# A change to a kernel

A Trainium2 kernel in raw Bass. Each change is traced through the code before it is run; then its result is given, and at the end why.

## The inputs

From the reference program:

~~~python
D_MODEL = 1024
BATCH = 1
SEQ = 256
DEPTH = 2
CHUNK = 128
EPS = 1e-6
A_GROUPS = 4
A_GROUP_DIM = 128
A_WIDTH = A_GROUPS * A_GROUP_DIM
B_HEADS = 4
B_KEY_DIM = 64
B_VAL_DIM = 128
B_QK_WIDTH = B_HEADS * B_KEY_DIM
B_V_WIDTH = B_HEADS * B_VAL_DIM
B_GATE_RANK = 16
B_GATE_NORMALIZER = 16.0
EVEN_SPLITS = (A_WIDTH, A_WIDTH, B_QK_WIDTH, B_QK_WIDTH, B_GATE_RANK, B_V_WIDTH, B_V_WIDTH)
EVEN_IN = sum(EVEN_SPLITS)
EVEN_MIX_WIDTH = A_WIDTH + B_V_WIDTH
C_HEADS = 16
C_HEAD_DIM = 64
C_WIDTH = C_HEADS * C_HEAD_DIM
ODD_SPLITS = (C_WIDTH, C_WIDTH, C_WIDTH, C_WIDTH, C_HEADS)
ODD_IN = sum(ODD_SPLITS)
D_FF_DENSE = 2816
N_EXPERTS = 8
TOP_K = 2
D_FF_EXPERT = 3584
N_EVEN = (DEPTH + 1) // 2
N_ODD = DEPTH // 2
GRID_W = 64
CTX_LEN = 256
ROPE_THETA = 10000.0
Q_BLOCK = 128
MLA_HEADS = 4
MLA_Q_RANK = 256
MLA_KV_RANK = 128
MLA_NOPE = 64
MLA_ROPE = 32
MLA_V = 64
DIFF_HEADS = 4
DIFF_QK = 32
DIFF_V = 2 * DIFF_QK
GQA_HEADS = 8
GQA_KV_HEADS = 2
GQA_DIM = 64
def setup_inputs(seed=0):
    out = dict(first_inputs(seed))
    for name, value in second_inputs(seed + 1).items():
        if name != "x":
            out[name + "_2"] = value
    return out
def setup_inputs(seed=0):
    import zlib
    import numpy as np
    out = dict(_drawn_inputs(seed))
    spreads = {}
    factors = {'even_ln_b': 3.379,
     'odd_q_g': 4.427,
     'odd_k_g': 4.613,
     'g_attn_pre_2': 2.837,
     'g_mla_q_2': 8.0,
     'g_mla_kv_2': 6.627,
     'lambda_q2_2': 4.157,
     'lambda_k2_2': 7.056,
     'g_diff_sub_2': 12.034,
     'g_gqa_q_2': 8.0,
     'g_gqa_k_2': 8.0,
     'g_ffn_post_2': 2.896,
     'lambda_q1_2': 4.005,
     'lambda_k1_2': 8.0}
    for name, (base, spread) in spreads.items():
        noise = np.random.default_rng([zlib.crc32(name.encode()), seed]).standard_normal(out[name].shape)
        drawn = base * np.exp(spread * noise) if base else spread * noise
        out[name] = __import__('jax').numpy.asarray(drawn.astype(out[name].dtype))
    for name, factor in factors.items():
        out[name] = (out[name] * factor).astype(out[name].dtype)
    return out
~~~

## The kernel

This version passes the check below. Parts that the changes do not touch are left out, as marked.

~~~python
from contextlib import ExitStack
import numpy as np
import concourse.bass as bass
from concourse import mybir
ALU = mybir.AluOpType
ACT = mybir.ActivationFunctionType
AX = mybir.AxisListType
F32 = mybir.dt.float32
F32R = mybir.dt.float32r
U32 = mybir.dt.uint32
I32 = mybir.dt.int32
P = 128
D = 1024
KT = D // P
# ... lines 15 to 21 left out
C_HEADS = 16
FF = 2816
FF_STEPS = FF // P
N_EXP, FF_EXP = 8, 3584
WIDE = 512
GROUPS = FF_EXP // WIDE
EXP_PACKS = 12 * GROUPS
# ... lines 29 to 34 left out
RING = 6
AHEAD = 5
N_EVEN_IN, N_ODD_IN, N_IN, N_IN_KV, N_ADA = 21, 33, 17, 9, 48
# ... lines 38 to 52 left out
    for _ in ("context", "latents"):
# ... lines 54 to 94 left out
def build(nc, w_packs, vecs, mats, x_t, ctx_t, w_s_t, b_s_row, ln_g_row, ln_b_row, gate_up, out_t):
    with ExitStack() as stack:
# ... lines 97 to 99 left out
        def ev(name):
            if name not in made:
                made[name] = stack.enter_context(nc.semaphore(name))
            return made[name]
# ... lines 104 to 110 left out
        tmp = sb("tmp", [P, KT, T])
        sq = sb("sq", [P, KT, T])
# ... lines 113 to 118 left out
        logit, sg, prod = (logit_sg[:, n * 2 * T:(n + 1) * 2 * T].rearrange("p (a t) -> p a t", t=T) for n in range(3))
# ... lines 120 to 131 left out
        def V(name, j=None):
            a, n = VEC[name]
            return vec[:, a:a + n] if j is None else vec[:, a + j:a + j + 1]
        def M(name):
            a, n = MAT[name]
            return mat[:, a:a + n]
        at = [0]
        def part(*shape, start=None):
            if start is not None:
                at[0] = start
            n = int(np.prod(shape))
            a = arena[:, at[0]:at[0] + n]
            at[0] += n
            assert at[0] <= 11264
            if len(shape) == 2:
                a = a.rearrange("p (a b) -> p a b", b=shape[1])
            if len(shape) == 3:
                a = a.rearrange("p (a b c) -> p a b c", b=shape[1], c=shape[2])
            return a
        cond_hi, cond_lo = (h[:].rearrange("p k t -> p (k t)")[:, 0:KT * P].rearrange("p (k m) -> p k m", m=P)
                            for h in (h_hi, h_lo))
        U = part(4, T, start=0)
# ... lines 154 to 158 left out
        OG = part(4, T)
# ... lines 160 to 172 left out
        GLR = logit[:, 0, :]
        OQ = part(8, T, start=0)
        OK = part(8, T)
        OV = part(2, D)
        OO = part(8, T)
# ... lines 178 to 183 stand in the diff
        GATE = part(2, N_EXP + 1)
        SLOT = part(2, N_EXP + 1)
        SEL = part(2, N_EXP)
        GATE2 = part(2, N_EXP)
# ... lines 188 to 203 left out
        psum = [stack.enter_context(nc.psum_tensor(f"bank{b}", [P, 512], F32)) for b in range(8)]
# ... lines 205 to 214 left out
        SCORE_BANKS = (0, 1, 4, 5)
# ... lines 216 to 256 left out
        ROPED = [("rot_gqa", "cos_gqa", "sin_gqa", P, QG[:, 0:2, :]),
# ... lines 258 to 265 left out
        def _(sp):
# ... lines 267 to 269 left out
            def load(first, c, it, slot, wait):
# ... lines 271 to 303 left out
        def _(pe):
# ... lines 305 to 307 left out
            wide = [0]
# ... lines 309 to 315 left out
            def linear():
                s = pos[0] % RING
                pe.wait_ge(lo_done, pos[0] + 1)
                if lin[0] >= 2:
                    pe.wait_ge(ev("lin_read"), lin[0] - 1)
                b = 4 + lin[0] % 2
                for k in range(KT):
                    input_tile(k)
                    ins = mm3(half(b, 0), h_hi[:, k, :], h_lo[:, k, :], k == 0, k == KT - 1, s, slice(k * P, (k + 1) * P))
                ins.then_inc(pack_used, 1)
                pos[0] += 1
                lin[0] += 1
# ... lines 328 to 340 left out
            def lin_all_read():
                pe.wait_ge(ev("lin_read"), lin[0])
                if wide[0]:
                    pe.wait_ge(ev("wide_read"), wide[0])
# ... lines 345 to 374 left out
            def ffn(steps):
# ... lines 376 to 388 left out
                def down(s, par, p, first=False, last=False):
# ... lines 390 to 392 left out
                    for m in range(KT):
                        ins = mm3(half(m // 2, m % 2), f_hi[:, par[0], :], f_lo[:, par[0], :],
                                  first and m % 2 == 0, last, slot, slice(m * P, (m + 1) * P), check=True)
# ... lines 396 to 400 left out
                down(0, (0, 4), base + 4, first=True)
# ... lines 402 to 409 left out
            def attention(kind):
# ... lines 411 to 413 left out
                pe.wait_ge(ev("qk_ready"), seen.next(ev("qk_ready")))
                def scores(u):
                    i, c = units[u]
                    hd, n = heads[i], n_keys(c) * P
                    if u >= 4:
                        pe.wait_ge(ev("exp_done"), seen.now(ev("exp_done")) + u - 3)
                    out = psum[SCORE_BANKS[u % 4]][:, 0:n]
                    if kind == "odd":
# ... lines 422 to 428 stand in the diff
                        pe.matmul(out, hd["q"](c), hd["keys"](n), start=True, stop=True).then_inc(ev("scores_done"), 1)
                def turn(u):
                    i, c = units[u]
                    pe.wait_ge(ev("prob_ready"), seen.now(ev("prob_ready")) + u + 1)
                    if u >= 2:
                        pe.wait_ge(ev("prob_t_ready"), seen.now(ev("prob_t_ready")) + u - 1)
                    for s in range(n_keys(c)):
                        ins = pe.transpose(psum[2 + u % 2][:, s * P:(s + 1) * P], PROBS[u % 4][:, s * P:(s + 1) * P], M("ident"))
                    ins.then_inc(ev("turned"), 1)
                def values(i):
                    hd = heads[i]
                    bank, row, w = hd["out"]
# ... lines 441 to 446 left out
                    for s in range(ns):
                        c0 = 0 if n_keys(0) > s else 1
                        ins = pe.matmul(psum[bank][row:row + 64, w * T + c0 * P:(w + 1) * T], hd["v"](s), pt[:, s, c0 * P:T],
# ... lines 450 to 453 left out
                for u in range(len(units)):
                    if u + 3 < len(units):
                        scores(u + 3)
                    turn(u)
# ... lines 458 to 464 left out
            def sparse_experts(base):
# ... lines 466 to 476 left out
                def turn(g):
                    pe.wait_ge(ev("m_prod"), g + 1)
                    for j in range(4):
                        ins = pe.transpose(psum[4][:, j * P:(j + 1) * P], PROD_WIDE[:, j * P:(j + 1) * P], M("ident"))
                    ins.then_inc(ev("m_turned"), 1)
# ... lines 482 to 504 left out
                for t in range(2):
                    for k in range(KT):
                        ins = pe.transpose(psum[2 * t + k // 4][:, (k % 4) * P:(k % 4 + 1) * P], tmp[:, k, t * P:(t + 1) * P],
                                           M("ident"))
# ... lines 509 to 511 left out
                with pe.Fori(0, N_EXP) as e:
                    p = e * EXP_PACKS + base
                    g = e * GROUPS
# ... lines 515 to 521 left out
                    turn(g)
                    up(1, p + (group_at(1) + 4), at + 4)
                    down(g, p + (group_at(1) + 8), at + 8, True, False)
                    for t in range(2):
                        pe.transpose(psum[7][:, t * P:(t + 1) * P], CHOICE[:, t, :], M("ident"))
# ... lines 527 to 529 left out
                    with pe.Fori(0, GROUPS - 2) as i:
                        at = base + group_at(2)
                        p2 = e * EXP_PACKS + i * 12 + at
                        g2 = e * GROUPS + i
                        ups(g2 + 2, p2, at)
# ... lines 535 to 542 stand in the diff
                for t in range(2):
                    ins = pe.transpose(psum[7][0:N_EXP, t * P:(t + 1) * P], GATE[:, t, 0:N_EXP], M("ident"))
                ins.then_inc(ev("gates_turned"), 1)
                pe.wait_ge(ev("gt_ready"), 1)
                for e in range(N_EXP):
                    ins = pe.matmul(half(e // 2, e % 2), M("pick")[0:N_EXP, e * P:(e + 1) * P], GT[0:N_EXP, :], start=True, stop=True)
                ins.then_inc(ev("gates_spread"), 1)
                def up(bank, p, at):
                    for q in range(4):
                        pe.wait_ge(lo_done, p + (q + 1))
                        for t in range(2):
                            k = 2 * q + t
                            for j in range(4):
                                ins = mm3(half(bank + j // 2, j % 2), h_hi[:, k, :], h_lo[:, k, :], k == 0 and j % 2 == 0,
# ... lines 557 to 562 left out
                def down(g, p, at, first=False, last=False):
                    for q in range(4):
# ... lines 565 to 567 left out
                        for m in range(KT):
                            ins = mm3(half(m // 2, m % 2), f_hi[:, q % 2, :], f_lo[:, q % 2, :], first and q == 0 and m % 2 == 0,
                                      last and q == 3, (at + q) % RING, slice(m * P, (m + 1) * P), check=True)
                        ins.then_inc(pack_used, 1)
                with pe.Fori(0, N_EXP) as e:
                    p = e * EXP_PACKS + base
                    g = e * GROUPS
# ... lines 575 to 616 left out
            pe.matmul(psum[6][:, 0:4], M("ones")[0:32, :], small[0:32, 0:4], start=True, stop=True).then_inc(ev("lam_sum"), 1)
# ... lines 618 to 639 left out
            for t in range(2):
                ins = pe.transpose(psum[7][:, t * P:(t + 1) * P], KD[:, t, :], M("ident"))
# ... lines 642 to 665 left out
                        ins = pe.matmul(o, ST[r:r + 64, h // 2, :], QI[r:r + 64, h // 2, :], start=False, stop=True)
            ins.then_inc(ev("gla_out"), 1)
            pe.wait_ge(ev("squares"), seen.next(ev("squares")))
            for b in range(2):
# ... lines 670 to 675 stand in the diff
            ffn(FF_STEPS)
            norm_sum()
            input_comes()
            def head_sums(squares, tiles):
                pe.wait_ge(ev("lin_read"), tiles)
                for k in range(8):
                    ins = pe.matmul(half(k // 2, k % 2), M("block64"), squares[:, k, :], start=True, stop=True)
                ins.then_inc(ev("sum_ready"), 1)
            lin_base = lin[0]
            for _ in range(11):
                linear()
            head_sums(sq, lin_base + 9)
            for _ in range(6):
                linear()
            linear_tokens(6)
            pe.wait_ge(ev("q_scaled"), 1)
# ... lines 692 to 697 stand in the diff
            input_comes()
            out_linears(True)
            input_comes()
            linear()
            lin_all_read()
            pe.wait_ge(ev("logits_ready"), 1)
            for t in range(2):
                ins = pe.transpose(psum[7][:, t * 8:t * 8 + 8], RLT[0:N_EXP, t * P:(t + 1) * P], M("ident")[0:N_EXP, 0:N_EXP])
            ins.then_inc(ev("logits_turned"), 1)
            pe.wait_ge(ev("chosen"), 1)
            pe.matmul(psum[7][:, 0:N_EXP], M("mask01"), SEL[:, 0, :], start=True, stop=True)
            pe.matmul(psum[7][:, 8:8 + N_EXP], M("ones"), SEL[:, 0, :], start=True, stop=False)
            pe.matmul(psum[7][:, 8:8 + N_EXP], M("mask01"), SEL[:, 1, :], start=False, stop=True)
            for t in range(2):
                ins = pe.matmul(psum[7][:, 16:16 + N_EXP], M("ones"), SEL[:, t, :], start=t == 0, stop=t == 1)
# ... lines 713 to 722 left out
            for l in range(2):
                for stream in ("context", "latents"):
# ... lines 725 to 729 left out
                    for _ in range(n_normed + 1):
                        linear()
# ... lines 732 to 744 left out
                    def rotate(n):
                        rot, _, _, rows, x = ROPED[n]
# ... lines 747 to 795 left out
                    pe.matmul(psum[0][:, :], M("block64"), sq[:, 0:2, :], start=True, stop=True).then_inc(ev("sum_ready"), 1)
# ... lines 797 to 806 left out
        def _(act):
# ... lines 808 to 811 left out
            def A(out, in_, func, **kw):
                return act.activation(out, in_, func, **kw)
            def step(ins):
                steps[0] += 1
                ins.then_inc(ev("act_step"), 1)
            def settle():
                act.wait_ge(ev("act_step"), steps[0])
            def wait(name, n=1):
                act.wait_ge(ev(name), seen.next(ev(name), n))
            def split_at(p, slot, turn, reuse):
                act.wait_ge(raw_in[slot], 16 * turn + 16)
# ... lines 823 to 825 left out
                A(w_hi[:, slot, :], raw[:, slot, :], ACT.Copy).then_inc(hi_done, 1)
# ... lines 827 to 843 left out
            def fm(out, func=ACT.Copy, **kw):
                b = lin_wait()
                A(out, half(b, 0), func, **kw).then_inc(ev("lin_read"), 1)
            def fm_squared(m):
                b = lin_wait()
                A(ZR[:, m, :], half(b, 0), ACT.Copy)
                A(sq[:, m, :], half(b, 0), ACT.Square).then_inc(ev("lin_read"), 1)
            def tokens_wide(bank, outs, func=ACT.Copy):
                for _ in range(4):
# ... lines 853 to 855 left out
                for tk in range(2):
                    for out, cols in outs:
                        ins = A(out[:, tk, :], psum[bank + tk][:, cols], func)
                    ins.then_inc(ev("wide_read"), 1)
                nwide[0] += 2
            def rsqrt_of(out, in_, scale, bias, sem):
                step(A(out, in_, ACT.Ln, scale=scale, bias=bias))
                settle()
# ... lines 864 to 871 left out
            def norm(shift=None):
                wait("sum_ready")
                rsqrt_of(rs2[:, nrs[0] % 2, :], half(6, 0), 1.0 / D, V("eps"), ev("rs_ready"))
                nrs[0] += 1
                if shift is not None:
# ... lines 877 to 884 stand in the diff
                for _ in range(n):
                    split_to(2 * N_ADA + nlin_pos[0] + AHEAD)
                    nlin_pos[0] += 1
                    nlin[0] += 1
            def ffn(n_steps):
                base = nffn[0]
                first = 2 * N_ADA + nlin_pos[0]
                split_to(first + AHEAD)
                p0 = nsplit[0]
                def one(s, par, off, it):
                    act.wait_ge(pack_used, first + 2 if isinstance(s, int) and s == 0 else s * 3 + (first + 1))
# ... lines 896 to 917 left out
            def attention(kind):
                heads, n_keys = heads_and_keys(kind)
                for u in range(2 * len(heads) + 2):
                    if u < 2 * len(heads):
                        n = n_keys(u % 2) * P
                        wait("max_ready")
                        src = logit[:, u % 2, 0:n] if kind == "odd" else psum[SCORE_BANKS[u % 4]][:, 0:n]
# ... lines 925 to 937 left out
            def experts(sparse):
# ... lines 939 to 941 left out
                def split(n, e, i=None):
                    while Ahead.n < n:
                        c = base + Ahead.n
                        p, turn = e * EXP_PACKS + c, e * (EXP_PACKS // RING) + c // RING
                        if i is not None:
                            p, turn = i * 12 + p, i * (12 // RING) + turn
# ... lines 948 to 957 left out
                def high(g):
                    if sparse:
                        act.wait_ge(ev("m_turned"), g + 1)
                        A(F_HI, psum[4][:, :].rearrange("p (j s) -> p j s", s=P), ACT.Copy).then_inc(ev("m_f_hi"), 1)
                def gathered(n):
                    act.wait_ge(ev("m_gathered"), n + 1)
                    for c in range(2):
                        ins = A(X_HI[:, 4 * c:4 * c + 4, :], psum[5 + c][:, :].rearrange("p (k s) -> p k s", s=P), ACT.Copy)
                    ins.then_inc(ev("m_x_hi"), 1)
                if sparse:
                    act.wait_ge(ev("m_h_turned"), 1)
                    for c in range(2):
                        ins = A(HT[:, 0, c * 512:(c + 1) * 512], psum[c][:, :], ACT.Copy)
                    ins.then_inc(ev("m_h_t0"), 1)
                    gathered(0)
                with act.Fori(0, N_EXP) as e:
                    Ahead.n = AHEAD
                    for n in (0, 1):
                        at = group_at(n)
                        split(at + 4 + AHEAD, e)
                        silu(e * GROUPS + n, e * EXP_PACKS + (base + at))
                        if n:
                            high(e * GROUPS)
                        split(at + 8 + AHEAD, e)
                    split(group_at(2) + AHEAD, e)
                    if sparse:
                        act.wait_ge(ev("m_choice_turned"), e + 1)
                        A(choice_t[:], half(7, 0), ACT.Copy)
                        A(SLOT_GATE, psum[7][:, T:T + 1], ACT.Copy).then_inc(ev("m_choice_t"), 1)
                    with act.Fori(0, GROUPS - 2) as i:
                        at = group_at(2)
                        split(at + 4 + AHEAD, e, i)
                        silu(e * GROUPS + i + 2, e * EXP_PACKS + i * 12 + (base + at))
                        high(e * GROUPS + i + 1)
# ... lines 992 to 999 stand in the diff
                        act.wait_ge(ev("m_choice_t"), e + 2)
                        for c in range(2):
                            ins = A(Y_HI[:, 4 * c:4 * c + 4, :], psum[2 + c][:, :].rearrange("p (k s) -> p k s", s=P), ACT.Copy,
# ... lines 1003 to 1005 left out
            A(cond_s[:].rearrange("p k s -> p (k s)"), V("cond"), ACT.Silu).then_inc(ev("cond_silu"), 1)
            split_to(RING)
            def ada_row(g, j):
# ... lines 1009 to 1011 left out
                A(ada_rows[0:2, j, :], psum[4 + j][0:2, :], ACT.Copy).then_inc(ev("ada_row"), 1)
# ... lines 1013 to 1026 left out
            norm(lambda k: V("zero"))
# ... lines 1028 to 1033 left out
            for t in range(2):
                A(GX[:, t, :], half(6, t), ACT.Identity, bias=V("gate_bias", t)).then_inc(ev("gx_ready"), 1)
            tokens_wide(0, [(VB, slice(0, 512))])
            wait("abs_ready")
            step(A(QQ, QQ, ACT.Exp))
            settle()
            A(QQ, QQ, ACT.Ln, bias=V("one")).then_inc(ev("softplus_ready"), 1)
# ... lines 1041 to 1047 left out
            step(A(small[:, 16:18], small[:, 16:18], ACT.Ln, bias=V("eps")))
            settle()
            A(small[:, 16:18], small[:, 16:18], ACT.Exp, scale=-0.5).then_inc(ev("rstd_ready"), 1)
            for t in range(4):
# ... lines 1052 to 1072 stand in the diff
            ndown[0] += 1
            squares(lat, parts=True)
            norm(lambda k: V("zero"))
            fm(OF)
            def with_square(out, square):
                b = lin_wait()
                A(out, half(b, 0), ACT.Copy)
                A(square, half(b, 0), ACT.Square).then_inc(ev("lin_read"), 1)
            def head_roots(r, scale, bias):
                wait("sum_ready")
                for b in range(4):
                    step(A(r[:, 2 * b:2 * b + 2, :], psum[b][:, :].rearrange("p (a t) -> p a t", a=2), ACT.Ln,
                           scale=scale, bias=V(bias)))
                settle()
# ... lines 1087 to 1089 left out
            for t in range(2):
                with_square(OK[:, t, :], tmp[:, t, :])
            head_roots(sq, 1.0, "eps64")
            for t in range(2, 8):
                with_square(OK[:, t, :], tmp[:, t, :])
            A(OF[0:C_HEADS], OF[0:C_HEADS], ACT.Identity, bias=V("forget_bias")[0:C_HEADS]).then_inc(ev("f_ready"), 1)
            wait("abs_ready")
            step(A(ONC[0:C_HEADS], ONC[0:C_HEADS], ACT.Exp))
            settle()
            A(ONC[0:C_HEADS], ONC[0:C_HEADS], ACT.Ln, bias=V("one")[0:C_HEADS]).then_inc(ev("softplus_ready"), 1)
            tokens_wide(6, [(OV[:, :, 0:512], slice(0, 512))])
            head_roots(tmp, 1.0 / 64, "eps")
# ... lines 1102 to 1110 left out
            act.sem_inc(ev("logits_ready"), 1)
# ... lines 1112 to 1125 left out
            for l in range(2):
                for s, (stream, x) in enumerate((("context", con), ("latents", lat))):
# ... lines 1128 to 1160 left out
                    A(h_hi[:, 0:n, :], tmp[:, 0:n, :], ACT.Copy).then_inc(ev("latents_hi"), 1)
# ... lines 1162 to 1169 left out
                    if not only_kv:
# ... lines 1171 to 1173 left out
                        for b in range(2):
                            A(QM[0:MLA_QK, 2 * b:2 * b + 2, :], psum[2 + b][0:MLA_QK, :].rearrange("p (a t) -> p a t", a=2),
                              ACT.Copy, scale=MLA_SCALE).then_inc(ev("qm_ready"), 1)
# ... lines 1177 to 1181 left out
                    A(sq[:, 0:2, :], tmp[:, 2:4, :], ACT.Square).then_inc(ev("squares"), 1)
# ... lines 1183 to 1204 left out
        def _(v):
# ... lines 1206 to 1213 left out
            def step(ins):
                steps[0] += 1
                ins.then_inc(ev("dve_step"), 1)
            def settle():
                v.wait_ge(ev("dve_step"), steps[0])
            def link(ins):
                step(ins)
                settle()
            def wait(name, n=1):
                v.wait_ge(ev(name), seen.next(ev(name), n))
# ... lines 1224 to 1238 left out
            def norm(x, gain, shift):
                rs = next_rs()
                def scale(k):
                    v.scalar_tensor_tensor(tmp[:, k, :], x[:, k, :], gain(k), rs, ALU.mult, ALU.mult).then_inc(ev("scaled"), 1)
# ... lines 1243 to 1250 left out
            def low_part(k):
                wait("h_hi_ready")
                v.tensor_tensor(h_lo[:, k, :], tmp[:, k, :], h_hi[:, k, :].bitcast(F32), ALU.subtract)\
                    .then_inc(ev("h_ready"), 1)
# ... lines 1255 to 1260 left out
            def add_linears(x):
                for m in range(KT):
# ... lines 1263 to 1267 left out
                    v.tensor_tensor(x[:, m, :], x[:, m, :], half(b, 0), ALU.add).then_inc(ev("lin_read"), 1)
                    if m % 2:
                        v.wait_ge(ev("lin_read"), nlin[0])
                        v.sem_inc(ev("x_part"), 1)
# ... lines 1272 to 1304 left out
            def experts(sparse):
# ... lines 1306 to 1328 left out
                def pair_parts(g, n):
                    v.wait_ge(ev("d_prod"), g + 1)
                    src = sq[:, 4 + 2 * n:6 + 2 * n, :]
                    v.tensor_copy(f_hi[:], src).then_inc(ev("d_f_hi"), 1)
                    v.wait_ge(ev("d_f_hi"), g * 2 + (n + 1))
                    v.tensor_tensor(f_lo[:], src, f_hi[:].bitcast(F32), ALU.subtract).then_inc(ev("d_split"), 1)
                def low(g):
                    v.wait_ge(ev("m_f_hi"), g + 1)
                    v.tensor_tensor(F_LO, psum[4][:, :].rearrange("p (j s) -> p j s", s=P), F_HI.bitcast(F32), ALU.subtract)\
                        .then_inc(ev("m_split"), 1)
# ... lines 1339 to 1351 left out
                def add(n):
                    v.wait_ge(ev("m_scattered"), n + 1)
                    for b in range(4):
                        ins = v.tensor_tensor(lat[:, 2 * b:2 * b + 2, :], lat[:, 2 * b:2 * b + 2, :],
                                              psum[SCATTER_BANKS[b]][:, :].rearrange("p (a t) -> p a t", a=2), ALU.add)
                    ins.then_inc(ev("m_added"), 1)
                def sparse_expert(e):
                    g, p = e * GROUPS, e * EXP_PACKS + base
                    split(8 + AHEAD, e)
                    product(g, p + 8)
                    add(e)
                    at = group_at(1)
                    split(at + 4 + AHEAD, e)
                    low(g)
# ... lines 1366 to 1370 left out
                    with v.Fori(0, GROUPS - 2) as i:
                        at = group_at(2)
                        g2, p2 = e * GROUPS + i + 1, e * EXP_PACKS + i * 12 + (base + at + 8)
                        split(at + 4 + AHEAD, e, i)
                        low(g2)
                        split(at + 8 + AHEAD, e, i)
# ... lines 1377 to 1384 stand in the diff
                        ins = v.scalar_tensor_tensor(Y_LO[:, 4 * c:4 * c + 4, :], psum[2 + c][:, :].rearrange("p (k s) -> p k s", s=P),
                                                     SLOT_GATE, Y_HI[:, 4 * c:4 * c + 4, :].bitcast(F32), ALU.mult, ALU.subtract)
                    ins.then_inc(ev("m_y_split"), 1)
                def dense_expert(e):
                    g, p = e * GROUPS, e * EXP_PACKS + base
# ... lines 1390 to 1400 left out
                    with v.Fori(0, GROUPS - 2) as i:
                        group(group_at(2), e * GROUPS + i + 2, e * EXP_PACKS + i * 12 + (base + group_at(2)), i)
                    Ahead.n = group_at(GROUPS) + AHEAD
                    split(EXP_PACKS - 2 + AHEAD, e)
                    v.wait_ge(pack_used, p + (EXP_PACKS - 2))
                    pair_parts(g + (GROUPS - 1), 1)
                    split(EXP_PACKS + AHEAD, e)
                    v.wait_ge(pack_used, p + EXP_PACKS)
                    for b in range(4):
                        ins = v.tensor_tensor(lat[:, 2 * b:2 * b + 2, :], lat[:, 2 * b:2 * b + 2, :],
                                              psum[b][:, :].rearrange("p (a t) -> p a t", a=2), ALU.add)
                    ins.then_inc(ev("d_added"), 1)
                if sparse:
# ... lines 1414 to 1418 left out
                    v.sem_inc(ev("m_h_t"), 1)
                    choose(0)
                    zero = V("zero")
                    for a in (Y_HI, Y_LO):
                        v.tensor_copy(a, zero.unsqueeze(2).to_broadcast([P, KT, P])).then_inc(ev("m_zeroed"), 1)
                    v.tensor_copy(choice_t[:], zero.to_broadcast([P, T])).then_inc(ev("m_zeroed"), 1)
                    v.wait_ge(ev("m_zeroed"), 3)
                    v.sem_inc(ev("m_y_split"), 1)
                    v.sem_inc(ev("m_choice_t"), 1)
# ... lines 1428 to 1431 left out
                    add(N_EXP)
                    v.wait_ge(ev("m_added"), N_EXP + 1)
                else:
# ... lines 1435 to 1441 left out
                    v.sem_inc(ev("d_added"), 1)
# ... lines 1443 to 1446 left out
            def attention(kind, pair_done):
# ... lines 1448 to 1453 left out
                for u in range(total + 3):
                    if u < total:
                        c = u % 2
                        n = n_keys(c) * P
                        wait("scores_done")
                        bank = psum[SCORE_BANKS[u % 4]]
                        src = bank[:, 0:n]
                        if kind == "odd":
# ... lines 1462 to 1470 stand in the diff
                        v.tensor_reduce(NEG_MAX[u % 4], src, AX.X, ALU.max, negate=True).then_inc(ev("max_ready"), 1)
                    if 1 <= u <= total:
                        w = u - 1
                        n = n_keys(w % 2) * P
                        v.wait_ge(ev("exp_done"), seen.now(ev("exp_done")) + w + 1)
                        link(v.reciprocal(RECIP[w % 4], SUM[w % 4]))
# ... lines 1477 to 1483 left out
            cond = cond_s[:].unsqueeze(2).to_broadcast([P, KT, P // 2, 2])
            hi, lo = (a.rearrange("p k (r s) -> p k r s", s=2) for a in (cond_hi, cond_lo))
            link(v.tensor_copy(hi, cond))
            v.tensor_tensor(lo, cond, hi.bitcast(F32), ALU.subtract).then_inc(ev("cond_ready"), 1)
            v.wait_ge(ev("vec_in"), 16)
            for l in range(2):
                lam = V(f"lambdas{l}")
# ... lines 1491 to 1500 left out
            for l in range(2):
                link(v.tensor_tensor(neg_lam[:, l:l + 1], small[:, 4 + 2 * l + 1:6 + 2 * l], small[:, 4 + 2 * l:5 + 2 * l], ALU.subtract))
# ... lines 1503 to 1505 left out
                src = psum[7][:, l * 96:(l + 1) * 96].rearrange("p (m s) -> p m s", s=2)
# ... lines 1507 to 1515 left out
            v.tensor_tensor(WS, WS, M("mask01").unsqueeze(1).to_broadcast([P, 4, P]), ALU.mult).then_inc(ev("ws_ready"), 1)
# ... lines 1517 to 1547 left out
            v.wait_ge(ev("wide_read"), nwide[0])
            for c in range(2):
                link(v.bn_stats(small[:, 32 + 6 * c:38 + 6 * c], VA[:, c, :]))
                link(v.bn_aggr(small[:, 48 + 2 * c:50 + 2 * c], small[:, 32 + 6 * c:38 + 6 * c]))
# ... lines 1552 to 1554 left out
            for c in range(2):
                step(v.tensor_scalar(VN[:, c, :], VA[:, c, :], small[:, 48 + 2 * c:49 + 2 * c], small[:, 16 + c:17 + c],
                                     ALU.subtract, ALU.mult))
            settle()
            v.wait_ge(ev("lng_in"), 16)
            v.wait_ge(ev("lnb_in"), 16)
            link(v.tensor_tensor(VN, VN, LNG.unsqueeze(1).to_broadcast([P, 2, A_W]), ALU.mult))
            v.tensor_tensor(VN, VN, LNB.unsqueeze(1).to_broadcast([P, 2, A_W]), ALU.add).then_inc(ev("vn_ready"), 1)
            others_read(2)
            wait("exps_ready", 4)
            for t in range(2):
                for c in range(2):
                    k3 = KTT[:, t, c * P:(c + 1) * P].unsqueeze(1).to_broadcast([P, 4, P])
                    step(v.tensor_tensor(EK[:, t, 4 * c:4 * c + 4, :], EK[:, t, 4 * c:4 * c + 4, :], k3, ALU.mult))
            step(v.tensor_tensor(QQ, QQ, QT, ALU.mult))
            step(v.tensor_tensor(QI, QI, QT[:, :, P:2 * P], ALU.mult))
            step(v.tensor_tensor(KD, KD, KTT[:, :, 0:P], ALU.mult))
            settle()
            v.sem_inc(ev("decays_ready"), 1)
# ... lines 1574 to 1576 left out
            wait("spatial_done")
            for b in range(2):
                for g in range(2):
                    src = half(2 + b, g).rearrange("p (c s) -> p c s", c=2)
# ... lines 1581 to 1587 stand in the diff
            for par in range(2):
                ins = v.tensor_tensor(ATS[:, par], psum[par][:, :].rearrange("p (a b) -> p a b", a=4),
                                      M("mask01").unsqueeze(1).to_broadcast([P, 4, P]), ALU.mult)
# ... lines 1591 to 1605 stand in the diff
            ffn(FF_STEPS)
            for b in range(4):
                if b < 3:
                    v.wait_ge(ev("bank_down"), b + 1)
                else:
                    v.wait_ge(pack_used, 2 * N_ADA + npos[0])
                v.tensor_tensor(lat[:, 2 * b:2 * b + 2, :], lat[:, 2 * b:2 * b + 2, :],
                                psum[b][:, :].rearrange("p (a t) -> p a t", a=2), ALU.add).then_inc(ev("x_part"), 1)
            nx[0] += 4
            v.wait_ge(ev("x_part"), nx[0])
            norm(lat, lambda k: V("g_odd_mix", k), lambda k: V("zero"))
            others_read(17)
            wait("rs_ready")
            v.scalar_tensor_tensor(OQ, OQ, V("odd_q_g"), sq[:], ALU.mult, ALU.mult).then_inc(ev("q_scaled"), 1)
            wait("f_ready")
            f, neg_c = OF[0:C_HEADS], ONC[0:C_HEADS]
            v.scalar_tensor_tensor(neg_c, f, -1.0, f, ALU.mult, ALU.min).then_inc(ev("abs_ready"), 1)
            wait("softplus_ready")
            link(v.scalar_tensor_tensor(f, f, 0.0, neg_c, ALU.min, ALU.subtract))
# ... lines 1625 to 1634 stand in the diff
            def odd_pair(hd):
                t = hd["tile"]
                v.tensor_tensor(tmp[:, t, :], half(hd["out"][0], 0), OO[:, t, :], ALU.mult).then_inc(ev("pair_read"), 1)
            attention("odd", odd_pair)
            v.wait_ge(ev("pair_read"), seen.next(ev("pair_read"), 8))
            def hand_on():
                for k in range(KT):
                    v.sem_inc(ev("scaled"), 1)
                for k in range(KT):
                    low_part(k)
            hand_on()
            add_linears(lat)
            norm(lat, lambda k: V("g_odd_ffn", k), lambda k: V("zero"))
            others_read(1)
            wait("logits_turned")
            link(v.tensor_copy(RL, psum[7][:, 0:2 * N_EXP].rearrange("p (t n) -> p t n", t=2)))
            for t in range(2):
                link(v.max(small[:, 32 + 8 * t:40 + 8 * t], RL[:, t, :]))
                link(v.max_index(GATE2[:, t, :].bitcast(U32), small[:, 32 + 8 * t:40 + 8 * t], RL[:, t, :]))
                link(v.tensor_copy(small[:, 16 + 2 * t:18 + 2 * t], GATE2[:, t, 0:2].bitcast(U32)))
# ... lines 1655 to 1657 left out
            link(v.tensor_scalar(small[:, 26:28], small[:, 24:26], 1.0, None, ALU.add))
            link(v.reciprocal(small[:, 26:28], small[:, 26:28]))
            link(v.tensor_tensor(small[:, 28:30], small[:, 26:28], small[:, 24:26], ALU.mult))
            link(v.memset(GATE, 0.0))
            link(v.memset(SLOT, 0.0))
            for t in range(2):
                first, second = (small[:, n + 2 * t:n + 1 + 2 * t] for n in (16, 17))
                ids = M("iota")[:, 0:N_EXP]
                step(v.tensor_scalar(GATE[:, t, 0:N_EXP], ids, first, small[:, 26 + t:27 + t], ALU.is_equal, ALU.mult))
# ... lines 1667 to 1670 left out
            v.sem_inc(ev("chosen"), 1)
# ... lines 1672 to 1677 left out
            v.sem_inc(ev("routed"), 1)
# ... lines 1679 to 1686 left out
            v.sem_inc(ev("x_ready"), 1)
# ... lines 1688 to 1691 left out
            v.sem_inc(ev("x_ready"), 1)
            for l in range(2):
                for s, (stream, x) in enumerate((("context", con), ("latents", lat))):
# ... lines 1695 to 1709 left out
                    v.sem_inc(ev("latents_normed"), 1)
                    def rope(n):
                        _, cos, sin, rows, z = ROPED[n]
                        w = z.shape[1]
                        wait("rotated")
                        src = psum[n % 4 if n < 6 else n % 2][0:rows, 0:w * T].rearrange("p (a t) -> p a t", a=w)
# ... lines 1716 to 1722 left out
                    if stream == "latents":
                        v.sem_inc(ev("rope_in"), 1)
# ... lines 1725 to 1746 left out
                    if stream == "latents":
                        v.sem_inc(ev("rope_in"), 1)
# ... lines 1749 to 1752 left out
                    if only_kv:
                        v.sem_inc(ev("context_keys_ready"), 1)
                        continue
                    v.sem_inc(ev("qk_ready"), 1)
                    def pair(hd):
                        t, b = hd["tile"], hd["out"][0]
                        if hd["kind"] == "diff":
                            link(v.tensor_scalar(sq[:, 4 + t, :], half(b, 1), neg_lam[:, l:l + 1], None, ALU.mult))
                            v.tensor_tensor(tmp[:, t, :], half(b, 0), sq[:, 4 + t, :], ALU.add).then_inc(ev("pair_read"), 1)
                        else:
                            v.tensor_copy(tmp[:, t, :], half(b, 0)).then_inc(ev("pair_read"), 1)
                    attention(stream, pair)
                    v.wait_ge(ev("pair_read"), seen.next(ev("pair_read"), 8))
                    v.sem_inc(ev("diff_ready"), 1)
# ... lines 1767 to 1779 left out
                    def add(k):
                        v.wait_ge(ev("post_scaled"), seen.next(ev("post_scaled"), 2))
                        v.tensor_tensor(x[:, k:k + 2, :], x[:, k:k + 2, :], tmp[:, k:k + 2, :], ALU.add).then_inc(ev("x_part"), 1)
# ... lines 1783 to 1787 left out
            v.sem_inc(ev("out_ready"), 1)
# ... lines 1789 to 1867 left out
    put("odd_k_g", np.tile(a["odd_k_g"][0], 2))
# ... lines 1869 to 1878 left out
def _matrices():
# ... lines 1880 to 1890 left out
    for name, dim, first in (("mla", 32, 64), ("diff", 32, 0), ("gqa", 64, 0)):
# ... lines 1892 to 1907 left out
    pick = np.zeros((N_EXP, N_EXP * P))
# ... lines 1909 to 1939 left out
~~~

## The check

Each version is built for the chip and then run in the instruction-level simulator with its race detector on. The run must end, and the outputs must be finite and agree with the reference within bounds. A version can fail by a data race, a semaphore race, a deadlock, NaN or inf, wrong values, a read of memory that it has not written, or a refusal by the build. The simulator fills memory that was never written with NaN and refuses most reads of bytes that still belong to an earlier tile.

## Change 1, to the kernel above

~~~diff
--- before.py
+++ after.py
@@ -178,6 +178,7 @@
         OC = part(T)
         ONC = part(T)
         OF = part(T)
+        OCT = part(2, C_HEADS)
         GB = part(8, T, start=0)
         RL = part(2, N_EXP, start=2048)
         RLT = part(T)
@@ -422,7 +423,6 @@
                         hh = hd["h"]
                         pick = M("head_id")[0:C_HEADS, hh:hh + 1]
                         pe.matmul(out, hd["q"](c), hd["keys"](n), start=True, stop=False)
-                        pe.matmul(out, OC[0:C_HEADS, c * P:(c + 1) * P], pick.to_broadcast([C_HEADS, n]), start=False, stop=False)
                         pe.matmul(out, pick.to_broadcast([C_HEADS, P]), ONC[0:C_HEADS, 0:n], start=False, stop=True)\
                           .then_inc(ev("scores_done"), 1)
                     else:
@@ -535,8 +535,8 @@
                         turn(g2 + 1)
                         up(1, p2 + 4, at + 4)
                         down(g2 + 1, p2 + 8, at + 8, False, False)
+                    turn(g + (GROUPS - 1))
                     gather(e + 1)
-                    turn(g + (GROUPS - 1))
                     down(g + (GROUPS - 1), p + (EXP_PACKS - 4), base + EXP_PACKS - 4, False, True)
                 scatter(N_EXP)
             def dense_experts(base):
@@ -670,6 +670,7 @@
                 ins = pe.matmul(psum[b][:, :], M("ones"), sq[:, 2 * b:2 * b + 2, :], start=True, stop=True)
             ins.then_inc(ev("sum_ready"), 1)
             input_comes()
+            pe.wait_ge(ev("gla_read"), 1)
             out_linears(True)
             input_comes()
             lin_all_read()
@@ -692,6 +693,11 @@
             head_sums(tmp, lin_base + 17)
             pe.wait_ge(ev("wide_read"), wide[0])
             linear_tokens(6)
+            pe.wait_ge(ev("gates_summed"), 1)
+            for c in range(2):
+                ins = pe.transpose(psum[0][:, c * C_HEADS:(c + 1) * C_HEADS], OC[0:C_HEADS, c * P:(c + 1) * P],
+                                   M("ident")[0:C_HEADS, 0:C_HEADS])
+            ins.then_inc(ev("gates_sum_turned"), 1)
             for _ in range(8):
                 linear()
             attention("odd")
@@ -877,8 +883,8 @@
                     for k in range(KT):
                         wait("scaled")
                         A(h_hi[:, k, :], tmp[:, k, :], ACT.Identity, bias=shift(k)).then_inc(ev("h_hi_ready"), 1)
-            def split_tmp():
-                for k in range(KT):
+            def split_tmp(first=0, end=KT):
+                for k in range(first, end):
                     wait("scaled")
                     A(h_hi[:, k, :], tmp[:, k, :], ACT.Copy).then_inc(ev("h_hi_ready"), 1)
             def skip_linears(n):
@@ -992,8 +998,8 @@
                         split(at + 12 + AHEAD, e, i)
                     Ahead.n = group_at(GROUPS) + AHEAD
                     if sparse:
+                        high(e * GROUPS + (GROUPS - 1))
                         gathered(e + 1)
-                        high(e * GROUPS + (GROUPS - 1))
                     split(EXP_PACKS + AHEAD, e)
                     if sparse:
                         act.wait_ge(pack_used, e * EXP_PACKS + (base + EXP_PACKS))
@@ -1052,21 +1058,23 @@
                 fm(U[:, t, :], ACT.Gelu_apprx_tanh)
             for t in range(4):
                 fm(OG[:, t, :], ACT.Silu)
+            split_tmp(0, 4)
             wait("gla_out")
             for b in range(2):
                 ins = A(sq[:, b:4:2, :], psum[4 + b][:, :].rearrange("p (a t) -> p a t", a=2), ACT.Square)
                 if b == 1:
                     ins.then_inc(ev("squares"), 1)
             for b in range(2):
-                step(A(tmp[:, b:4:2, :], psum[4 + b][:, :].rearrange("p (a t) -> p a t", a=2), ACT.Copy))
+                step(A(tmp[:, 4 + b:8:2, :], psum[4 + b][:, :].rearrange("p (a t) -> p a t", a=2), ACT.Copy))
             settle()
+            act.sem_inc(ev("gla_read"), 1)
             wait("sum_ready")
             for b in range(2):
                 step(A(sq[:, 4 + 2 * b:6 + 2 * b, :], psum[b][:, :].rearrange("p (a t) -> p a t", a=2), ACT.Ln,
                        scale=1.0 / P, bias=V("eps")))
             settle()
             A(sq[:, 4:8, :], sq[:, 4:8, :], ACT.Exp, scale=-0.5).then_inc(ev("rs_ready"), 1)
-            split_tmp()
+            split_tmp(4, 8)
             squares(lat, parts=True, linears=True)
             norm(lambda k: V("zero"))
             ffn(FF_STEPS)
@@ -1377,8 +1385,8 @@
                         product(g2 + 1, p2)
                         split(at + 12 + AHEAD, e, i)
                     Ahead.n = group_at(GROUPS) + AHEAD
+                    low(g + (GROUPS - 1))
                     gathered(e + 1)
-                    low(g + (GROUPS - 1))
                     split(EXP_PACKS + AHEAD, e)
                     v.wait_ge(ev("m_y_hi"), e + 1)
                     for c in range(2):
@@ -1462,9 +1470,10 @@
                             if u >= 2:
                                 v.wait_ge(ev("exp_done"), seen.now(ev("exp_done")) + u - 1)
                             d = c * P
+                            gate = OCT[:, c, u // 2:u // 2 + 1]
                             if c:
-                                step(v.tensor_copy(logit[:, 1, 0:P], bank[:, 0:P]))
-                            link(v.tensor_tensor(logit[:, c, d:d + P], bank[:, d:d + P], M("mask_add"), ALU.add))
+                                step(v.tensor_scalar(logit[:, 1, 0:P], bank[:, 0:P], gate, None, ALU.add))
+                            link(v.scalar_tensor_tensor(logit[:, c, d:d + P], bank[:, d:d + P], gate, M("mask_add"), ALU.add, ALU.add))
                             src = logit[:, c, 0:n]
                         elif u >= 4:
                             v.wait_ge(ev("exp_done"), seen.now(ev("exp_done")) + u - 3)
@@ -1581,7 +1590,8 @@
                     step(v.tensor_tensor(sq[:, 4 + 2 * b + g, :].rearrange("p (c s) -> p c s", c=2), src,
                                          BS[:, 2 * b + g, :].unsqueeze(1).to_broadcast([P, 2, P]), ALU.add))
             settle()
-            link(v.tensor_tensor(U, U, sq[:, 4:8, :], ALU.mult))
+            for k in range(4):
+                v.tensor_tensor(tmp[:, k, :], U[:, k, :], sq[:, 4 + k, :], ALU.mult).then_inc(ev("scaled"), 1)
             wait("kd_turned")
             v.tensor_copy(KDT, psum[7][:, 0:2 * P].rearrange("p (a b) -> p a b", a=2)).then_inc(ev("kdt_ready"), 1)
             wait("gla_scores")
@@ -1591,15 +1601,14 @@
             ins.then_inc(ev("ats_ready"), 1)
             wait("state_done")
             v.tensor_copy(ST, psum[6][:, 0:2 * P].rearrange("p (a b) -> p a b", a=2)).then_inc(ev("state_ready"), 1)
+            for k in range(4):
+                low_part(k)
             wait("rs_ready")
-            link(v.tensor_tensor(tmp[:, 0:4, :], tmp[:, 0:4, :], sq[:, 4:8, :], ALU.mult))
+            link(v.tensor_tensor(tmp[:, 4:8, :], tmp[:, 4:8, :], sq[:, 4:8, :], ALU.mult))
             for h in range(4):
-                step(v.scalar_tensor_tensor(OG[:, h, :], tmp[:, h, :], V("head_g", h), OG[:, h, :], ALU.mult, ALU.mult))
-            settle()
-            for k in range(KT):
-                src = U[:, k, :] if k < 4 else OG[:, k - 4, :]
-                v.tensor_copy(tmp[:, k, :], src).then_inc(ev("scaled"), 1)
-            for k in range(KT):
+                v.scalar_tensor_tensor(tmp[:, 4 + h, :], tmp[:, 4 + h, :], V("head_g", h), OG[:, h, :], ALU.mult, ALU.mult)\
+                    .then_inc(ev("scaled"), 1)
+            for k in range(4, KT):
                 low_part(k)
             add_linears(lat)
             norm(lat, lambda k: V("g_even_ffn", k), lambda k: V("zero"))
@@ -1625,10 +1634,15 @@
             link(v.memset(logit[:, 0, :], 1.0))
             link(v.tensor_tensor_scan(OC[0:C_HEADS], logit[0:C_HEADS, 0, :], f, 0.0, ALU.mult, ALU.add))
             link(v.tensor_scalar(neg_c, OC[0:C_HEADS], -1.0, None, ALU.mult))
+            v.sem_inc(ev("gates_summed"), 1)
             others_read(4, 4)
             wait("rs_ready")
-            v.scalar_tensor_tensor(OK, OK, V("odd_k_g"), tmp[:], ALU.mult, ALU.mult).then_inc(ev("qk_ready"), 1)
+            v.scalar_tensor_tensor(OK, OK, V("odd_k_g"), tmp[:], ALU.mult, ALU.mult).then_inc(ev("k_scaled"), 1)
+            v.wait_ge(ev("k_scaled"), 1)
             others_read(4, 4)
+            wait("gates_sum_turned")
+            link(v.tensor_copy(OCT, psum[0][:, 0:2 * C_HEADS].rearrange("p (c h) -> p c h", c=2)))
+            v.sem_inc(ev("qk_ready"), 1)
             others_read(8)
             v.wait_ge(ev("lin_read"), nlin[0])
             v.wait_ge(ev("q_scaled"), 1)
~~~

### Trace

1. The diff, hunk by hunk.
- `OCT = part(2, C_HEADS)`: 32 more arena elements after `OF`.
- PE odd `scores`: the middle matmul that adds `OC` goes.
- PE sparse experts: `turn(g+6)` moves before `gather(e+1)`.
- PE: a `gla_read` wait stands before `out_linears(True)`.
- PE odd: `gates_summed` wait, two transposes of `OC` into `psum[0]` columns 0:32, increment of `gates_sum_turned`.
- ACT: `split_tmp(first, end)`; `high` before `gathered`; early `split_tmp(0, 4)`; GLA copies go to `tmp[:, 4:8]`; `gla_read` is incremented; later `split_tmp(4, 8)`.
- DVE: `low` before `gathered`; `gate` scalar in the odd logits; U product into `tmp[:, 0:4]`; head product in place in `tmp[:, 4:8]`; `low_part` in two halves.
- DVE odd: `gates_summed`, `k_scaled`, copy of bank 0 to `OCT`, then `qk_ready`.

2. Arena. `OQ`, `OK`, `OV`, `OO` take 4 x 2048 = 8192 elements, and `OC`, `ONC`, `OF` take 768, ending at 8960. `OCT` ends at 8992, below 11264. `GB` restarts at 0 and `RL` at 2048, so neither moves.

3. Score arithmetic. Formerly out[q, key] gained OC[h, cP+q]. Transpose c puts OC[h, cP+q] at partition q, column c*16+h, and the rearranged copy gives `OCT[q, c, h]`. The read is `OCT[:, c, u // 2]`. For u=0 it is (c 0, head 0), for u=17 (c 1, head 8), for u=31 (c 1, head 15). This needs `heads[i]["h"] == i`; the head table is left out. With c=1, columns 0:P get the gate and P:2P get gate plus mask; with c=0 only 0:P is used. Each added DVE form has one PSUM tensor input; the gate and the mask are in SBUF from partition 0. The accumulation group still has one start (q times keys) and one stop (`ONC`). The value path holds on the printed lines.

4. Does the expert swap close a cycle? For e=0, the loop's i=4 has g2=5 on DVE and calls `product(6)`, so `m_prod` reaches 7 before `low(6)`. PE `turn(6)` waits for 7, and ACT `high(6)` waits for `m_turned` 7. DVE `low(6)` waits for `m_f_hi` 7. Only then do the three engines handle gather 1. All three moved together, so no crossed order appears. Middle expert e=3: g=21, `turn(27)` waits for 28, which `product(27)` in its loop supplies. For e=7 the last is `turn(55)` on 56.

5. Buffers of the swap: bank 4 is rewritten by `turn(6)` after `down(5)`, which consumes the split that DVE made from bank 4. `F_HI` is overwritten after `m_turned` 7, later in PE order than `down(5)`. `gathered` reads banks 5 and 6 only. One implied order is lost: `down(g+6)` no longer comes after DVE's `gathered(e+1)`. Whether the next `ups` waits on its own for the split X stands in the omitted lines 515 to 520; no finding rests there.

6. GLA half: can the early `split_tmp(0, 4)` starve anything? DVE increments `scaled` four times directly after the spatial sums; ACT takes four and writes `h_hi[:, 0:4]`. ACT has by then consumed the last input linear in `fm(OG[:, 3])`, so PE's reads of the old `h_hi` are past. DVE goes on to `kdt_ready`, `ats_ready` and `state_ready`, which PE needs for `gla_out`, and only then runs `low_part(0..3)`. No cycle is visible.

7. Data of that half: the copies for b=0 fill `tmp` tiles 4 and 6, and for b=1 tiles 5 and 7, so tiles 0 to 3 stay whole. ACT overwrites `sq[:, 4:8]` only after four `scaled`, each attached to a DVE read of those tiles. `rs_ready` orders the ACT copies before DVE's multiply. The second four `scaled` follow the head products. Totals stay 8 `scaled`, 8 `h_hi_ready` and 8 `h_ready`, with U in 0..3 and OG in 4..7 as before. Whether a hidden view aliases `tmp` is not printed.

8. Why `gla_read`: the linears write banks 4 and 5, which ACT reads for Square and Copy. `settle()` followed by `act.sem_inc(ev("gla_read"), 1)` and PE's wait close that reuse.

9. Now the transposes into `psum[0]`. Who read bank 0 last? `head_sums(tmp, lin_base + 17)` writes `half(k // 2, k % 2)`, banks 0 to 3. ACT reads them in `head_roots(tmp, 1.0 / 64, "eps")`, an Ln from `psum[b]` with b=0 first. PE next waits `wide_read`, runs `linear_tokens(6)`, waits `gates_summed`, and transposes into bank 0.

10. Does `wide_read` cover that Ln? ACT's printed order is `tokens_wide(6, ... 0:512)`, then `head_roots(tmp, ...)`. The value PE waits for is reached in `tokens_wide`, before the Ln. It does not cover it.

11. Does `gates_summed` cover it? DVE reaches it after `wait("softplus_ready")`, the memset, the scan and the negation. ACT signals `softplus_ready` before `tokens_wide`. `others_read(4, 4)` and `wait("rs_ready")` come after `v.sem_inc(ev("gates_summed"), 1)`. It does not cover it either.

12. Could the packs of the second token block carry the order? The odd input uses 17 linears, then packs 17..20, then 21..24, then 8 more: 33 in all. By the printed `skip_linears` formula ACT splits to position + `AHEAD` before counting. At position 20 that is 25 packs, numbers 0..24, which already includes the whole second block, before `head_roots(tmp)`. DVE's matching low parts fall in the first `others_read(4, 4)`, ahead of `rs_ready`. So `lo_done` brings no order after the Ln. The body of `linear_tokens` is left out; the printed ACT stream has no increment that both follows the Ln and is needed there.

13. What ordered bank 0 before the change? The next writer was `scores(0)`, behind `qk_ready`, which DVE gave after `rs_ready`. The earlier reuse, by the second `head_sums`, stands behind `q_scaled`, again after `rs_ready`. The new transposes stand in front of any such wait. The Trainium skill's PSUM page says a TensorE write and a ScalarE read in one bank and quadrant collide, at different addresses too. Here the columns 0:32 also overlap those the Ln reads.

14. The later side: `OCT` is copied after `gates_sum_turned`, linked, then `qk_ready` releases `scores(0)` into bank 0. That is ordered. The extra waits make no cycle, since the transposes need only packs up to 24.

15. Weighing: arithmetic, space and progress hold as far as printed. The fault met first is PE's transposes into bank 0 against ACT's second head-root Ln, with no semaphore between them. A long token block usually separates them in time, but issue distance is not order. The expected report is a data race on bank 0; the residual doubt is a hidden wait in `linear_tokens`.

Verdict before the run: it fails with a data race (chance of passing: 20 in 100).

### Result

The version failed with a data race.

~~~text
PsumBankConflict: PSUM bank conflict (core 0): PE WRITE(bank0) and the earlier Activation READ(bank0) both use PSUM bank 0, partitions 0-31, and nothing orders them: the earlier instruction is Activation instruction #392 and engine PE is only synchronized with Activation instructions through #391.
Prior Instruction I-10059 : ACT Activation wait:S[sum_ready]>=6 out=[dt.float32@tmp_set:[[2048, 128], [1, 512]]] in=[dt.float32@bank0_set:[[512, 128], [1, 512]], dt.float32@vec_set+2:[[249, 128], [1, 1]], 0.015625, 0] func=ActivationFunctionType.Ln  update:S[act_step]++1
Current Instruction I-2396 :  PE Matmult wait:S[gates_summed]>=1 out=[dt.float32@bank0_set:[[512, 128], [1, 16]]] in=[dt.float32@mat_set:[[3728, 16], [1, 16]], dt.float32@arena_set+8192:[[11264, 16], [1, 128]]] start_tensor_calc=True stop_tensor_calc=True is_transpose=True tile_size=(32, 128) tile_position=(0, 0) 
~~~

## Trying a fix

Steps 9 to 11 found it. The PE WRITE on bank 0 is the transpose waiting for `gates_summed` 1; the earlier Activation instruction #392 is the Ln with scale 0.015625, that is 1/64, of `head_roots(tmp, 1.0 / 64, "eps")`. PE is synchronized only through #391, so `gates_summed` has to follow `rs_ready`.

~~~diff
--- before.py
+++ after.py
@@ -1635,7 +1635,7 @@
             link(v.tensor_tensor_scan(OC[0:C_HEADS], logit[0:C_HEADS, 0, :], f, 0.0, ALU.mult, ALU.add))
             link(v.tensor_scalar(neg_c, OC[0:C_HEADS], -1.0, None, ALU.mult))
-            v.sem_inc(ev("gates_summed"), 1)
             others_read(4, 4)
             wait("rs_ready")
+            v.sem_inc(ev("gates_summed"), 1)
             v.scalar_tensor_tensor(OK, OK, V("odd_k_g"), tmp[:], ALU.mult, ALU.mult).then_inc(ev("k_scaled"), 1)
             v.wait_ge(ev("k_scaled"), 1)
~~~

DVE now increments `gates_summed` after `rs_ready`, which the code likely attaches behind the settled Ln steps, so all four bank reads precede the transposes. The count stays 1. No cycle shows: ACT's second head roots need `head_sums(tmp, ...)`, which PE issues before its wait, and DVE signals before its second `others_read(4, 4)`. What remains is a fault that the early stop hid, in the `OCT` arithmetic or the sparse expert swap. Chance of passing: 84 in 100.

The patched version passed the check.

The pass confirms that the transposes now come after ACT's reads of bank 0; the patched version was not run on a chip. The patch cures the race. The forecast guessed at the left-out lines that raise `rs_ready`. "Has to follow `rs_ready`" is too strong: another free bank, or a PE wait on ACT's settled Ln steps, would also do. Given up is overlap: the transposes now wait for the whole second `head_roots`, where bank 0 needs only its first Ln. By the count of step 12 the first of the 8 linears needs pack 25, which ACT splits only after that `head_roots`, so the linears were behind it without the patch too; this count rests partly on left-out lines.

## Why change 1 failed

The deciding rule is in the Trainium skill's PSUM page: a TensorE write and a ScalarE read on one bank and quadrant must be ordered. Before the change, the next writer of the bank was `scores(0)`, behind `qk_ready`, which DVE gave only after `rs_ready`. On a chip an overlap raises `PSUM_COLLISION` and can corrupt the read. How often the two would overlap was not run.

The trace in hindsight. The verdict before the run was right. Steps 9 to 13 decided it, and they hold. The arena count of step 2 is supported by the message, which places `OC` at `arena_set+8192`. The result settles the doubt over a hidden wait in `linear_tokens`: none orders PE after the Ln. Step 3 (`hd["h"]` against `u // 2`), step 5 (`ups` and the split X) and step 7 (aliases of `tmp`) rested on left-out lines; the patched version keeps all three pieces of code, so the simulator run finds no fault in them. Step 12 relied partly on an unseen body. Step 4's "Only then" is too strong: on the printed lines PE issues `gather(e + 1)` after `turn(6)` and ACT runs `gathered(e + 1)` after `high(6)`, and only DVE's `gathered(e + 1)` stands behind `low(6)`. Its finding of no cycle does not depend on this.

To carry over. When new PE work is placed in a PSUM bank ahead of the old next writer, find the last access, read or write, that each other engine makes to that bank and quadrant, and check that some semaphore PE has already awaited is raised after that access, not merely by an engine that later waits for it.
